# Two-layer encoder with biased attention, retention, LRU, gates and layer normalization

A Trainium2 kernel in Tile, and a series of changes to it. Each change is traced through the code, then its result is given.

The kernel streams weight chunks from DRAM through three `raw` slots on the sync queue and splits each into a rounded high part and a low remainder, so that three float32r matmuls stand in for one full-precision product. Each layer walks a fixed list of weight units. Attention, the LRU, retention and normalization run beside it as Python generators, which `tick` resumes at paced delays. Code order therefore fixes what each engine receives and in which order, and dependency tracking inserts the waits between engines. Large activations share the fifteen slots of `slab`, smaller ones share fourteen `tmp` slots, and matmul results use six PSUM tiles: two `mm`, two `sc`, one `tp` and one `pv`.

## The inputs

The reference program's inputs, by name, type and shape:

~~~text
x_prompt: float32 [1, 512, 1024]
x_sample: float32 [1, 32, 1024]
p_prompt: float32 [2, 1, 512, 256]
p_sample: float32 [2, 1, 32, 256]
cache_k_a: float32 [2, 1, 256, 8, 64]
cache_v_a: float32 [2, 1, 256, 8, 64]
state_ret: float32 [2, 1, 8, 64, 64]
state_conv: float32 [2, 1, 3, 512]
state_lru: float32 [2, 1, 512]
w_in: float32 [2, 1024, 8192]
rel_table: float32 [2, 8, 257]
gn_gain: float32 [2, 512]
conv_w: float32 [2, 4, 512]
conv_b: float32 [2, 512]
w_gate_a: float32 [2, 8, 64, 64]
b_gate_a: float32 [2, 512]
w_gate_x: float32 [2, 8, 64, 64]
b_gate_x: float32 [2, 512]
lru_lambda: float32 [2, 512]
w_branch: float32 [2, 3, 512, 1024]
w_out: float32 [2, 1024, 1024]
ln_gain: float32 [2, 1024]
ln_bias: float32 [2, 1024]
w_ple: float32 [2, 256, 1024]
w_ple_gate: float32 [2, 1024, 1024]
~~~

## The kernel

This version passes the check below. Parts that the changes do not touch are left out, as marked.

~~~python
from contextlib import ExitStack
import numpy as np
import concourse.bass as bass
import concourse.tile as tile
from concourse import mybir
from concourse._compat import with_exitstack
F32 = mybir.dt.float32
F32R = mybir.dt.float32r
AF = mybir.ActivationFunctionType
ALU = mybir.AluOpType
MUL, ADD, SUB = ALU.mult, ALU.add, ALU.subtract
L = 2
D = 1024
NP, NS = 512, 32
N = NP + NS
H2 = N // 2
SPANS = ((0, 288), (288, N))
MM0 = 512 - SPANS[0][1]
TILES = ((0, 128), (128, 256), (256, 288), (288, 416), (416, N))
TILES_OF = ((0, 1, 2), (3, 4))
PAST = 256
HB = 64
ALPHA = float((2 * L) ** 0.25)
EPS = 1e-5
NEG = -1e30
BRANCH = {"A": 0, "B": 1, "C": 2}
COL0 = {"qa": 0, "ka": 512, "va": 1024, "za": 1536, "qb": 2048, "kb": 2560, "vb": 3072, "zb": 3584,
        "xr": 4096, "zc": 4608, "gA": 5120, "gB": 6144, "gC": 7168}
def layer_units():
# ... lines 30 to 35 left out
    for br in "CAB":
        u += [[("z" + br.lower(), t)] for t in range(4)]
        for f in range(8):
            u += [[("g" + br, f)], [("b" + br, f)]]
    u += [[(k, f)] for k in ("wo", "pg") for f in range(8)]
    return u
def blocks_of(kind):
    return 2 if kind == "pl" else 4 if kind[0] == "b" else 8
UNITS = layer_units()
BLOCKS = [(kind, t, k) for g in UNITS for k in range(blocks_of(g[0][0])) for kind, t in g]
NB = len(BLOCKS)
NCH = NB // 8
AT = {k: BLOCKS.index((k, 0, 0)) for k in ("xr", "wg", "pg")}
LEAD = 8
HELD = (6, 2)
WARM = 16
PACE = {
    "turn": 2, "tk": 1, "bc0": 3, "bc1": 4, "x": 5,
    "va0": 5, "va": 3, "step": 8, "attn_end": 9, "at1": 3, "at2": 2, "at3": 3, "sample": 11, "sa1": 4, "sa2": 4,
    "sa3": 3, "lt0": 2, "lt00": 8, "lt1": 8, "lt2": 5, "lt3": 3, "lru0": 3, "lru1": 3, "lru2": 1, "lru3": 3,
    "rope1": 6, "rope2": 5, "rope3": 3, "tok": 2, "kv": 4, "mu": 2, "mu2": 2, "dec": 2, "rs": 2, "y1": 3,
    "y2": 1, "y3": 1, "gn": 8, "gn1": 2, "gn2": 6, "gn3": 2}
VEC = {"va": 0, "tok": 0, "p0": 0, "p1": 0, "pt": 0, "kv": 0, "pv": 1, "yb": 0}
C_ID, C_O64, C_O1K, C_MK = 0, 128, 256, 384
C_COS, C_SIN = 512, 512 + N
C_XQ = C_SIN + N
C_XK = C_XQ + 4 * 128
C_G128, C_G32 = C_XK + 4 * 128, C_XK + 4 * 128 + 4
NC_ = C_G32 + 4
P_CW, P_CB, P_BA, P_BX, P_LAM, P_GN, P_LG, P_LB = 0, 16, 20, 24, 28, 32, 36, 44
P_SC, P_SL = 52, 64
P_S0 = 68
NPAR = P_S0 + 256
def constants():
    c = np.zeros((128, NC_), np.float32)
    c[:, C_ID:C_ID + 128] = np.eye(128)
    c[:64, C_O64:C_O64 + 64] = 1 / 64
    c[64:, C_O64 + 64:C_O64 + 128] = 1 / 64
    c[:, C_O1K:C_O1K + 128] = 1 / 1024
    inv = (np.float32(10000.0) ** (-np.arange(32, dtype=np.float32) / np.float32(32))).astype(np.float32)
    pos = np.concatenate([np.arange(NP), PAST + np.arange(NS)]).astype(np.float32)
    ang = (pos[None, :] * inv[:, None]).astype(np.float32).astype(np.float64)
    c[:, C_COS:C_COS + N] = np.tile(np.cos(ang), (4, 1))
    c[:, C_SIN:C_SIN + N] = np.concatenate([-np.sin(ang), np.sin(ang)] * 2)
    lg = np.log1p(-np.exp2(-5.0 - np.arange(8))).astype(np.float32).astype(np.float64)
    i = np.arange(128)
    c[:, C_MK:C_MK + 128] = i[None, :] >= i[:, None]
    for h in range(8):
        rows = slice(64 * (h % 2), 64 * (h % 2) + 64)
        p = h // 2
        c[rows, C_XQ + p * 128:C_XQ + (p + 1) * 128] = np.exp(lg[h] * (i + 1.0))[None]
        c[rows, C_XK + p * 128:C_XK + (p + 1) * 128] = np.exp(-lg[h] * (i + 1.0))[None]
        c[rows, C_G128 + p] = np.exp(lg[h] * 128.0)
        c[rows, C_G32 + p] = np.exp(lg[h] * 32.0)
    return c
def bc(ap, dims):
    return bass.AP(ap.tensor, ap.offset, [ap.ap[0], *dims])
@with_exitstack
def encoder(ctx: ExitStack, tc, xT, pT, W, RB, KC, VC, PAR, CST, LGB, o_y, o_k, o_v, o_rp, o_rs, o_cv, o_lr):
    nc = tc.nc
    V, S, G, T, Q = nc.vector, nc.scalar, nc.gpsimd, nc.tensor, nc.sync
    pool = lambda name, bufs, **k: ctx.enter_context(tc.tile_pool(name=name, bufs=bufs, **k))
    cp = pool("cp", 1)
    slab = pool("slab", 15)
    wr = pool("wr", 3)
    wp = pool("wp", LEAD // 4 + 2)
    tp_ = pool("tmp", 14)
    sm = pool("sm", 6)
    qs = pool("qs", 1)
    PS = bass.MemoryType.PSUM
    ps_mm = pool("ps_mm", 2, space=PS)
    ps_sc = pool("ps_sc", 2, space=PS)
    ps_tp = pool("ps_tp", 1, space=PS)
    ps_pv = pool("ps_pv", 1, space=PS)
    def sl(name, dt=F32, shape=(128, 4, N)):
        return slab.tile(list(shape), dt, tag="slab", name=name)
    def tmp(name, shape=(128, N)):
        return tp_.tile(list(shape), F32, tag="tmp", name=name)
    def psum(kind):
        if kind == "mm":
            return ps_mm.tile([128, 1024], F32, tag="mm", name="mm")
        return {"sc": ps_sc, "tp": ps_tp, "pv": ps_pv}[kind].tile([128, 512], F32, tag=kind, name=kind)
    cst = cp.tile([128, NC_], F32, name="cst")
    par = [cp.tile([128, NPAR], F32, name=f"par{l}") for l in range(L)]
    eps = cp.tile([128, 1], F32, name="eps")
    sp = cp.tile([128, 2, L, 4], F32, name="sp")
    zero = cp.tile([128, H2], F32R, name="zero")
    mhalf = cp.tile([128, 3], F32, name="mhalf")
    bst = cp.tile([128, L, 5, 3, 6], F32, name="bst")
    lnst = cp.tile([128, L, 2, 15], F32, name="lnst")
    warm = cp.tile([128, 1], F32, name="warm")
    o64 = cp.tile([128, 128], F32R, name="o64")
    ident = cst[:, C_ID:C_ID + 128]
    jobs = []
    clock = [0]
    def add(job, delay=1):
        jobs.append([job, clock[0] + delay])
    def tick():
        clock[0] += 1
        stream()
        for j in list(jobs):
            while j[1] <= clock[0]:
                d = next(j[0], None)
                if d is None:
                    jobs.remove(j)
                    break
                j[1] = clock[0] + d
    def need(env, key):
        while key not in env:
            assert jobs, key
            tick()
    raw, parts, held = {}, {}, {}
    at = {"load": 0, "split": 0, "use": 0, "more": 0}
    def load(pieces=1, between=lambda: None):
        c = at["load"]
        while c in held:
            c += 1
        if c < L * NCH:
            t = wr.tile([128, 8, 128], F32, tag="raw", name="raw")
            raw[c] = t
            for k in range(0, 8, 8 // pieces):
                Q.dma_start(out=t[:, k:k + 8 // pieces, :], in_=W[c // NCH, c % NCH, :, k:k + 8 // pieces, :])
                if k == 0:
                    between()
            at["load"] = c + 1
    def split(n, h, lo, step=4):
        for k in range(0, 4, step):
            t = raw[n // 8][:, n % 8 + k:n % 8 + k + step]
            S.copy(h[:, k:k + step], t)
            V.tensor_tensor(lo[:, k:k + step], t, h[:, k:k + step].bitcast(F32), SUB)
        parts[n // 4] = (h, lo)
    def hold(n):
        held[n // 8] = sl("held", F32R, (128, 2, 8, 128))
        return [[held[n // 8][:, i, k:k + 4] for i in range(2)] for k in range(0, 8, 4)]
    def stream(lead=LEAD):
        while at["split"] < L * NB and at["split"] <= at["use"] + at["more"] + lead:
            n = at["split"]
            kind, f, k = BLOCKS[n % NB]
            if n // 4 not in parts:
                if kind == "wg" or kind == "pg" and f >= HELD[n // NB]:
                    if n % 8 == 0:
                        at["hold"] = hold(n)
                    h, lo = at["hold"][n % 8 // 4]
                else:
                    h = wp.tile([128, 4, 128], F32R, tag="wh", name="wh")
                    lo = wp.tile([128, 4, 128], F32R, tag="wl", name="wl")
                split(n, h, lo, 2 if n < 8 else 4)
                if n % 8 == 4:
                    load()
            at["split"] += 4
    def split_ahead(l):
        for c in range((l + 1) * NCH, (l + 1) * NCH + (AT["xr"] + 16) // 8):
            t = wr.tile([128, 8, 128], F32, tag="raw", name="raw")
            raw[c] = t
            Q.dma_start(out=t, in_=W[c // NCH, c % NCH])
            views = hold(8 * c)
            yield 8
            for i, v in enumerate(views):
                split(8 * c + 4 * i, *v)
                yield 6
    def block(ps, xh, xl, first, last, hfs=(0, 1), n=None):
        if n is None:
            n = at["use"]
            at["use"] += 1
        h, lo = parts[n // 4]
        for i, (w, x) in enumerate(((h, xh), (h, xl), (lo, xh))):
            for hf in hfs:
                a, b = SPANS[hf]
                T.matmul(ps[:, MM0 + a:MM0 + b], lhsT=w[:, n % 4, :], rhs=x[:, a:b],
                         start=first and i == 0, stop=last and i == 2)
    def copy(what, c=0):
        v = VEC[what]
        return V.tensor_copy if v == 1 or v == 2 and c % 2 else S.copy
    def hilo(h, lo, src):
        S.copy(h, src)
        V.tensor_tensor(lo, src, h.bitcast(F32), SUB)
    def busy(n):
        ps = psum("mm")
        for _ in range(n):
            T.matmul(ps[:, :H2], lhsT=zero[:, :128], rhs=zero, start=True, stop=True)
    st = {"xh": [sl("xh", F32R) for _ in range(2)], "xl": [sl("xl", F32R) for _ in range(2)]}
    x0 = [sl("x0") for _ in range(2)]
    ple_in = {}
    def ple_load(l):
        pr = sl("pr")
        ple_in[l] = (pr, sl("phl", F32R))
        for k in range(2):
            Q.dma_start(out=pr[:, k], in_=pT[l, :, k])
    def ple_split(l):
        pr, p2 = ple_in[l]
        for k in range(2):
            hilo(p2[:, k], p2[:, 2 + k], pr[:, k])
    V.memset(zero.bitcast(F32), 0.0)
    busy(WARM)
    V.memset(eps, EPS)
    V.memset(mhalf, -0.5)
    V.memset(lnst, 0.0)
    S.copy(warm, eps)
    load(2, lambda: ple_load(0))
    for k in range(0, 8, 2):
        if k < 4:
            load()
        Q.dma_start(out=x0[k // 4][:, k % 4:k % 4 + 2], in_=xT[:, k:k + 2])
    for l in range(L):
        Q.dma_start(out=par[l], in_=PAR[l])
    def decay_rates():
        t = tmp("rates", (128, 5, L, 4))
        lam, ng, e, z, acc = (t[:, i] for i in range(5))
        for l in range(L):
            V.tensor_copy(lam[:, l], par[l][:, P_LAM:P_LAM + 4])
        stt = V.scalar_tensor_tensor
        steps = [(V.tensor_scalar, ng, lam, -1.0, None, MUL), (V.tensor_tensor, z, lam, ng, ALU.max),
                 (S.activation, e, z, AF.Exp, 0.0, -1.0), (V.tensor_scalar, z, e, 2.0, None, ADD),
                 (V.reciprocal, z, z), (V.tensor_tensor, e, e, z, MUL), (V.tensor_tensor, z, e, e, MUL),
                 (V.tensor_scalar, acc, z, 1.0 / 17, None, MUL)]
# ... lines 251 to 257 left out
    def layer(l, env, nxt):
        pa = par[l]
        def pcol(c, t):
            return pa[:, c + t:c + t + 1]
        def flip(dst, src, c0, rows, eng):
            tp = psum("tp")
            for t in range(4):
                T.transpose(tp[:rows, t * 128:(t + 1) * 128], src[:, t, c0:c0 + rows], ident)
            eng(dst, tp[:rows])
        def tok_steps(src, tok, toks, d):
            for c in range(5):
                flip(tok[:, c] if c < 4 else toks, src, c * 128, 128 if c < 4 else NS, copy("va" if src is env["VA"] else "tok", c))
                yield d
        def bias_loads(p):
            for j in range(2):
                b = tmp("bias", (128, 512))
                Q.dma_start(out=b, in_=RB[l, 2 * p + j])
                env["bias", p, j] = b
        def va_job():
            tok, toks = sl("vatok", shape=(128, 4, 512)), tmp("vatoks", (NS, 512))
            yield from tok_steps(env["VA"], tok, toks, PACE["va"])
            env["vatok"], env["vatoks"] = tok, toks
        def exps(x, sc, b):
            s = sm.tile([128, 4], F32, tag="sst", name="sst")
            V.tensor_tensor_reduce(out=x, in0=sc, in1=b, scale=-1.0, scalar=3e38, op0=ADD, op1=ALU.min,
                                   accum_out=s[:, 0:1])
            S.activation(x, x, AF.Exp, bias=s[:, 0:1], scale=-1.0, accum_out=s[:, 1:2])
            return x, s
        def norm(x, s):
            V.reciprocal(s[:, 2:3], s[:, 1:2])
            V.tensor_scalar(x, x, s[:, 2:3], None, MUL)
        def attn_job():
            while not all(k in env for k in ("vatok", "gates", ("K", 0))):
                yield 2
            env["ya"] = sl("ya")
            env["pvs"] = []
            bias_loads(0)
            yield 4
            for p in range(4):
                while ("K", p) not in env:
                    yield 2
                for j in range(2):
                    G.memset(env["bias", p, j][0:64, 448:512], NEG)
                for qs in ((0, 1), (2,), (3,)):
                    if qs[0] == 2 and p < 3:
                        bias_loads(p + 1)
                    add(attn_step(p, qs))
                    yield PACE["step"]
            yield PACE["attn_end"]
            flush()
            env["ya1"] = True
        def flush():
            while env["pvs"]:
                env["pvs"].pop(0)()
        def attn_step(p, qs):
            QTh, QTl, KTh, KTl = (env[k] for k in ("QTh", "QTl", "KTh", "KTl"))
            flush()
            scs, xs, todo = [psum("sc") for _ in range(2)], [], []
            o = 0
            now = [], []
            for j in range(2):
                xs.append(tmp("sx", (128, 512)))
            for i in qs:
                n = (i + 1) * 128
                for k, (q_, k_) in enumerate(((QTh, KTh), (QTl, KTh), (QTh, KTl))):
                    for j in range(2):
                        r = slice(64 * j, 64 * j + 64)
                        T.matmul(scs[j][:, o:o + n], lhsT=q_[r, p, i * 128:i * 128 + 128], rhs=k_[r, p, :n],
                                 start=k == 0, stop=k == 2)
                for j in range(2):
                    now[j].append((xs[j][:, o:o + n], scs[j][:, o:o + n], env["bias", p, j][:, 512 - n:]))
                o += n
            for j in range(2):
                for a in todo:
                    norm(*a)
                todo = [exps(*a) for a in now[j]]
                yield PACE["at1"]
            for a in todo:
                norm(*a)
            yield PACE["at2"]
            for j in range(2):
                tp = psum("tp")
                for c in range(0, o, 128):
                    T.transpose(tp[:, c:c + 128], xs[j][:, c:c + 128], ident)
                copy("p%d" % j)(xs[j][:, :o], tp[:, :o])
                yield PACE["at3"]
            env["pvs"].append(lambda: attn_pv(p, qs, xs))
        def attn_pv(p, qs, xs):
            if qs[0] == 0:
                env["pv"] = psum("pv")
            pv = env["pv"]
            o = 0
            for i in qs:
                for kt in range(i + 1):
                    for j in range(2):
                        h = 2 * p + j
                        T.matmul(pv[64 * j:64 * j + 64, i * 128:i * 128 + 128],
                                 lhsT=env["vatok"][:, kt, h * 64:h * 64 + 64], rhs=xs[j][:, o:o + 128],
                                 start=kt == 0, stop=kt == i)
                    o += 128
            if qs[-1] == 3:
                copy("pv")(env["ya"][:, p, :NP], pv)
        def sample_loads():
            t = sl("kvc", shape=(128, 4 * N))
            ks = t[:, :4 * (PAST + NS)].rearrange("p (a b) -> p a b", a=4)
            vc = t[:, 4 * (PAST + NS):].rearrange("p (a b) -> p a b", a=2)
            Q.dma_start(out=ks[:, :, :PAST], in_=KC[l])
            Q.dma_start(out=vc, in_=VC[l])
            V.tensor_copy(ks[:, :, PAST:], env["kn"])
            return ks, vc
        def sample_job():
            ks, vc = sample_loads()
            sb = [tmp("sb", (128, PAST + NS)) for _ in range(2)]
            for h in range(8):
                Q.dma_start(out=sb[h % 2][32 * (h // 2):32 * (h // 2) + 32],
                            in_=RB[l, h, 0:NS, 128:128 + PAST + NS])
            while "ya" not in env:
                yield 2
            yield PACE["sample"]
            xs = []
            for j in range(2):
                r = slice(64 * j, 64 * j + 64)
                sc = psum("sc")
                for p in range(4):
                    T.matmul(sc[32 * p:32 * p + 32, :PAST + NS], lhsT=env["qs"][r, p], rhs=ks[r, p],
                             tile_position=(64 * j, 32 * p))
                xs.append(exps(tmp("sx", (128, PAST + NS)), sc[:, :PAST + NS], sb[j]))
                yield PACE["sa1"]
            for x in xs:
                norm(*x)
            yield PACE["sa2"]
            pts = []
            for j in range(2):
                x = xs[j][0]
                tp = psum("tp")
                for kt in range(3):
                    rows = 128 if kt < 2 else NS
                    T.transpose(tp[:rows, kt * 128:(kt + 1) * 128], x[:, kt * 128:kt * 128 + rows], ident)
                x = tmp("PT", (128, 384))
                copy("pt")(x[:, :256], tp[:, :256])
                copy("pt")(x[:NS, 256:], tp[:NS, 256:384])
                pts.append(x)
                yield PACE["sa3"]
            pv = psum("sc")
            for p in range(4):
                for kt in range(3):
                    rows = 128 if kt < 2 else NS
                    for j in range(2):
                        h = 2 * p + j
                        hs = slice(h * 64, h * 64 + 64)
                        T.matmul(pv[64 * j:64 * j + 64, p * 32:p * 32 + 32],
                                 lhsT=vc[:, kt, hs] if kt < 2 else env["vatoks"][:, hs],
                                 rhs=pts[j][:rows, kt * 128 + p * 32:kt * 128 + p * 32 + 32],
                                 start=kt == 0, stop=kt == 2, tile_position=(0, 64 * j))
            V.tensor_copy(env["ya"][:, :, NP:], pv[:, :128].rearrange("p (a b) -> p a b", a=4))
            env["ya2"] = True
        W547 = NP + 3 + NS
        def lru_tile(t):
            if t == 0:
                env["lru"] = [sl("lru_r"), sl("lru_i"), sl("lru_a")]
            R, I, _ = env["lru"]
            xrp = env["xrp"]
            xc = tmp("xc", (128, W547))
            S.activation(xc, xrp[:, t, 0:W547], AF.Identity, scale=pcol(P_CW, t), bias=pcol(P_CB, t))
            for j in range(1, 4):
                V.scalar_tensor_tensor(xc, xrp[:, t, j:j + W547], pcol(P_CW + 4 * j, t), xc, MUL, ADD)
            yield PACE["lt1"]
            xch, xcl = (tp_.tile([128, W547], F32R, tag="tmp", name="xch") for _ in range(2))
            hilo(xch, xcl, xc)
            yield PACE["lt2"]
            for g in range(2):
                w, lo = ([parts[(l * NB + AT["wg"] + g * 4 + t) // 4][i][:, t] for i in range(2)])
                ps = psum("sc"), psum("pv")
                for i, (wg, x) in enumerate(((w, xch), (w, xcl), (lo, xch))):
                    for p_, c0 in ((ps[0], 0), (ps[1], W547 - 274)):
                        T.matmul(p_[:, :274], lhsT=wg, rhs=x[:, c0:c0 + 274], start=i == 0, stop=i == 2)
                d = (I if g else R)[:, t]
                b_ = pcol(P_BX if g else P_BA, t)
                S.activation(d[:, :274], ps[0][:, :274], AF.Sigmoid, bias=b_)
                S.activation(d[:, 274:NP], ps[1][:, 1:NP - 273], AF.Sigmoid, bias=b_)
                S.activation(d[:, NP:], ps[1][:, 274 - NS:274], AF.Sigmoid, bias=b_)
                yield PACE["lt3"]
            G.tensor_tensor(I[:, t, :NP], I[:, t, :NP], xc[:, :NP], MUL)
            G.tensor_tensor(I[:, t, NP:], I[:, t, NP:], xc[:, NP + 3:], MUL)
            if t == 3:
                env["gates"] = True
                add(lru_job())
        def lru_job():
            R, I, A = env["lru"]
            for t in range(4):
                S.activation(A[:, t], R[:, t], AF.Exp, scale=sp[:, 1, l, t:t + 1])
                S.activation(R[:, t], R[:, t], AF.Tanh, scale=sp[:, 0, l, t:t + 1])
                yield PACE["lru0"]
            y = I
            for t in range(4):
                r, a = R[:, t], A[:, t]
                V.scalar_tensor_tensor(r, a, 1.0, r, ADD, MUL)
                V.tensor_scalar(a, r, -1.0, 1.0, MUL, ADD)
                V.scalar_tensor_tensor(r, a, 1.0, r, ADD, MUL)
                yield PACE["lru1"]
            for t in range(4):
                S.activation(R[:, t], R[:, t], AF.Sqrt)
                yield PACE["lru2"]
            for t in range(4):
                G.tensor_tensor(R[:, t], R[:, t], I[:, t], MUL)
                yield PACE["lru3"]
                V.tensor_tensor_scan(y[:, t, :NP], A[:, t, :NP], R[:, t, :NP], 0.0, MUL, ADD)
                V.tensor_tensor_scan(y[:, t, NP:], A[:, t, NP:], R[:, t, NP:], pcol(P_SL, t), MUL, ADD)
            yield 2
            env["yc"] = y
            Q.dma_start(out=o_lr[l, :, :, 0:1], in_=y[:, :, NP - 1:NP])
            Q.dma_start(out=o_lr[l, :, :, 1:2], in_=y[:, :, N - 1:N])
        def rope_tile(key, t, x):
            a = env[key][:, t]
            sw = tmp("swap")
            for b in range(0, 128, 64):
                Q.dma_start(out=sw[b:b + 32], in_=a[b + 32:b + 64])
# ... lines 475 to 486 left out
        def ret_job():
# ... lines 488 to 490 left out
            KB = env["KB"]
# ... lines 492 to 512 left out
            mu = sm.tile([128, 64], F32, tag="mu", name="mu", bufs=1)
# ... lines 514 to 551 left out
            QB = env["QB"]
# ... lines 553 to 562 left out
            yield 2
            def scores(p):
                scs = [psum("sc") for _ in range(2)]
                for c in range(4):
                    cc = slice(c * 128, c * 128 + 128)
                    for j in range(2):
                        r = slice(64 * j, 64 * j + 64)
                        T.matmul(scs[j][:, cc], lhsT=KB[r, p, cc], rhs=QB[r, p, cc])
                return scs
            yield 4
            scs = scores(0)
            for p in range(4):
                inn = []
                for sc in scs:
                    x = tmp("inner", (128, 512))
                    V.tensor_tensor(x.rearrange("p (c i) -> p c i", c=4), sc.rearrange("p (c i) -> p c i", c=4),
                                    bc(mask, [[0, 4], [1, 128]]), MUL)
                    inn.append(x)
                    yield PACE["y1"]
                yield PACE["y2"]
                pv = psum("pv")
                for c in range(1, 4):
                    cc = slice(c * 128, c * 128 + 128)
                    T.matmul(pv[:, cc], lhsT=std[:, (c - 1) * 4 + p], rhs=QB[:, p, cc], start=c == 1, stop=False)
                for c in range(4):
                    cc = slice(c * 128, c * 128 + 128)
                    for j in range(2):
                        h = 2 * p + j
                        T.matmul(pv[64 * j:64 * j + 64, cc], lhsT=vt[:, c, h * 64:h * 64 + 64], rhs=inn[j][:, cc],
                                 start=False, stop=c == 3)
                if p < 3:
                    scs = scores(p + 1)
                copy("yb")(QB[:, p, :NP], pv)
                yield PACE["y3"]
            pv = psum("pv")
            for q in range(4):
                for j in range(2):
                    h = 2 * q + j
                    T.matmul(pv[64 * j:64 * j + 64, q * 32:q * 32 + 32], lhsT=vts[:, h * 64:h * 64 + 64],
                             rhs=ins[:, j, q], start=q == 0, stop=False, tile_position=(0, 64 * j))
            for q in range(4):
                T.matmul(pv[:, q * 32:q * 32 + 32], lhsT=std[:, 12 + q], rhs=QB[:, q, NP:], start=False, stop=q == 3)
            S.copy(QB[:, :, NP:], pv[:, :128].rearrange("p (a b) -> p a b", a=4))
            yield 2
            env["yb_"] = QB
            for t in range(4):
                add(group_norm(t), 1 + PACE["gn"] * t)
        def group_norm(t):
# ... lines 611 to 614 left out
            h, lo = (tp_.tile([128, N], F32R, tag="tmp", name="sqh") for _ in range(2))
# ... lines 616 to 632 left out
        def span(hf):
            return slice(0, N) if hf is None else slice(*SPANS[hf])
        last = l == L - 1
        def rt(f, hf):
            return env["r", f // 4][:, f % 4, span(hf)]
        bs = bst[:, l]
        def turn(ps, c, f0, f1):
            a, b = TILES[c]
            for f in range(f0, f1):
                T.transpose(ps[:b - a, f % 4 * 128:f % 4 * 128 + 128], env["r", f // 4][:, f % 4, a:b], ident)
        def stats(ps, c, i, f0, f1):
            n = TILES[c][1] - TILES[c][0]
            V.bn_stats(bs[:n, c, i], ps[:n, f0 % 4 * 128:(f1 - 1) % 4 * 128 + 128])
        def stats_job(hf, q):
            for c in range(5) if hf is None else TILES_OF[hf]:
                n = TILES[c][1] - TILES[c][0]
                ps = psum("sc")
                turn(ps, c, 4 * q, 4 * q + 4)
                stats(ps, c, q, 4 * q, 4 * q + 4)
                if last:
                    env["tk", c, q] = tmp("tk", (128, 512))
                    S.copy(env["tk", c, q][:n], ps[:n])
                yield PACE["tk"]
            if q:
                add(ln_job(hf), 0)
        def stats_end(t):
            for c in TILES_OF[1]:
                if t == 6:
                    env["tk", c, 1] = psum("tp" if c == 3 else "pv")
                ps = env["tk", c, 1]
                turn(ps, c, *((4, 7) if t == 6 else (7, 8)))
                stats(ps, c, 1 + t % 6, *((4, 7) if t == 6 else (7, 8)))
                yield 0
            if t == 7:
                add(ln_job(1), 0)
        def ln_job(hf):
# ... lines 669 to 683 left out
            AB = []
# ... lines 685 to 692 left out
            A = tmp("lnA")[:, span(hf)]
# ... lines 694 to 712 left out
        def tok_ln(hf, tiles, mv, A, B):
# ... lines 714 to 716 left out
            for q, i, c in work:
                n = TILES[c][1] - TILES[c][0]
                x = env["tk", c, q][:n]
                y = xs[q, i] = tmp("ty", (128, 512))[:n] if hf and q else x
                V.scalar_tensor_tensor(y, x, mv[:n, i, 0:1], gain[:n, q], SUB, MUL)
                if not hf:
                    yield 1
            for q, i, c in work:
                a, b = TILES[c]
                n = b - a
                y = xs[q, i]
                V.scalar_tensor_tensor(y, y, A[:n, i:i + 1], bias[:n, q], MUL, ADD)
                Q.dma_start(out=o_y[a:b, 512 * q:512 * q + 512], in_=y)
                if not hf:
                    yield 1
        KEY = {"ka": "KT", "va": "VA", "qb": "QB", "kb": "KB", "vb": "VB"}
        def evac(kind, t, ps, hf=None):
            pv = ps[:, MM0:MM0 + N]
            if kind in KEY:
                key = KEY[kind]
                if t == 0:
                    env[key] = sl(key)
                d = env[key][:, t]
                if kind == "kb":
                    S.mul(d, pv, 0.125)
                else:
                    S.copy(d, pv)
                if kind == "ka":
                    if t == 0:
# ... lines 746 to 761 left out
            elif kind == "qa":
                if t == 0:
                    env["QTh"], env["QTl"] = sl("QTh", F32R), sl("QTl", F32R)
                    env["qs"], env["kn"] = (qs.tile([128, 4, NS], F32, name=k) for k in ("qs", "kn"))
# ... lines 766 to 800 left out
            elif kind[0] == "b":
# ... lines 802 to 807 left out
                else:
                    V.tensor_tensor(sg, pv, sg, MUL)
                    m = env["m", a][:, b]
                    (V if kind == "bB" and t == 7 else G).tensor_tensor(m, m, sg, ADD)
                    if kind == "bB":
                        if b == 0:
                            env["mh", a], env["ml", a] = sl("mh", F32R), sl("ml", F32R)
                        hilo(env["mh", a][:, b], env["ml", a][:, b], m)
            elif kind == "pl":
                if t % 4 == 0:
                    env["ple", t // 4] = sl("ple")
                S.copy(env["ple", t // 4][:, t % 4], pv)
            elif kind == "wo":
                a, b = t // 4, t % 4
                if b == 0:
                    env["r", a] = sl("r")
                r, xh_, xl_ = env["r", a][:, b], st["xh"][a][:, b], st["xl"][a][:, b]
                V.scalar_tensor_tensor(r, xh_.bitcast(F32), ALPHA, pv, MUL, ADD)
                V.scalar_tensor_tensor(r, xl_.bitcast(F32), ALPHA, r, MUL, ADD)
                hilo(xh_, xl_, r)
            elif kind == "pg":
                if t == 7 and hf and l == L - 1:
                    for _ in gate(t, ps, hf):
                        pass
                else:
                    add(gate(t, ps, hf), 0)
        def gate(t, ps, hf):
            r = rt(t, hf)
            sg = tmp("sg")[:, span(hf)]
            S.activation(sg, ps[:, MM0:MM0 + N][:, span(hf)], AF.Sigmoid)
            yield 1
            V.tensor_tensor(sg, sg, env["ple", t // 4][:, t % 4, span(hf)], MUL)
            V.tensor_tensor(r, r, sg, ADD)
            if t == 3 or t == 7 and not (last and hf):
                yield PACE["turn"]
                add(stats_job(hf, t // 4), 0)
            elif t in (6, 7) and last and hf:
                add(stats_end(t), 2 * (t == 6))
        def by_halves(units, together):
# ... lines 847 to 850 left out
            for hf in range(2):
                for i, (u, k) in enumerate(order):
# ... lines 853 to 858 left out
                    block(pss[u], st["xh"][k // 4][:, k % 4], st["xl"][k // 4][:, k % 4], k == 0, k == 7, (hf,),
                          first + i if hf else None)
                    if not together and k == 7:
                        evac(*units[u], pss[u], hf)
            if together:
                for u, ps in zip(units, pss):
                    evac(*u, ps)
        p2 = ple_in[l][1]
        for group in UNITS:
            kind, t = group[0]
            if kind == "wg":
                at["use"] += 8
                at["more"] = 0
                continue
            if l + 1 < L and kind == "wo" and t == 3:
                add(split_ahead(l))
            if l + 1 == L and kind == "pg" and t == 0:
                env["gb"] = sl("gb", shape=(128, 2048))
                Q.dma_start(out=env["gb"], in_=bass.AP(LGB.tensor, LGB.offset, [[0, 128], [1, 2048]]))
            if l + 1 < L and kind == "pg":
                if t == 0:
                    ple_load(l + 1)
                if t == 2:
                    ple_split(l + 1)
            nk = blocks_of(kind)
            if kind == "pg" and t == HELD[l]:
                by_halves([("pg", f) for f in range(t, 8)], False)
                break
            if l and kind == "xr" and t == 0:
# ... lines 888 to 908 left out
    def x_job(env):
        for k in range(8):
            a, b = k // 4, k % 4
            hilo(st["xh"][a][:, b], st["xl"][a][:, b], x0[a][:, b])
            env["x", k, 0] = env["x", k, 1] = True
            yield 2
        Q.dma_start(out=cst, in_=CST)
        yield 2
        yield from decay_rates()
        S.copy(o64, cst[:, C_O64:C_O64 + 128])
    with tc.manual_schedule():
        envs = [{} for _ in range(L + 1)]
        stream(2)
        ple_split(0)
        add(x_job(envs[0]), PACE["x"])
        for l in range(L):
            layer(l, envs[l], envs[l + 1])
        while jobs:
            tick()
def kernel(**inputs):
    import concourse.bacc as bacc
    from concourse.bass_utils import run_bass_kernel_spmd
    g = {k: np.asarray(v) for k, v in inputs.items()}
    f32 = np.float32
    def feat(a, t):
        a = np.moveaxis(a, -1, 0)
        return np.moveaxis(a.reshape(t, 128, *a.shape[1:]), 0, 1)
    xT = feat(np.concatenate([g["x_prompt"][0], g["x_sample"][0]]), 8)
    pT = np.stack([feat(np.concatenate([g["p_prompt"][l, 0], g["p_sample"][l, 0]]), 2) for l in range(L)])
    W = np.empty((L, NCH, 128, 8, 128), f32)
    for l in range(L):
        for n, (kind, t, k) in enumerate(BLOCKS):
            if kind == "wg":
                W[l, n // 8, :, n % 8] = 0
                for b in range(2):
                    r = slice(64 * b, 64 * b + 64)
                    W[l, n // 8, r, n % 8, r] = g["w_gate_x" if k // 4 else "w_gate_a"][l, 2 * (k % 4) + b]
                continue
            if kind in COL0:
                w, c = g["w_in"][l], COL0[kind] + t * 128
            else:
                c = t * 128
                w = (g["w_branch"][l, BRANCH[kind[1]]] if kind[0] == "b" else
                     g[{"pl": "w_ple", "wo": "w_out", "pg": "w_ple_gate"}[kind]][l])
            W[l, n // 8, :, n % 8] = w[k * 128:k * 128 + 128, c:c + 128]
    idx = np.clip(384 + np.arange(128)[:, None] - np.arange(512)[None], -128, 128) + 128
    RB = np.ascontiguousarray(g["rel_table"][:, :, idx])
    KC = np.stack([feat(g["cache_k_a"][l, 0].reshape(PAST, 512), 4) for l in range(L)])
    VC = np.stack([g["cache_v_a"][l, 0].reshape(2, 128, 512).transpose(1, 0, 2) for l in range(L)])
    PAR = np.empty((L, 128, NPAR), f32)
    for l in range(L):
        put = lambda c, a: PAR[l, :, c:c + a[0].size].__setitem__(slice(None), a.reshape(128, -1))
        for j in range(4):
            put(P_CW + 4 * j, feat(g["conv_w"][l, j], 4))
        for c, k, t in ((P_CB, "conv_b", 4), (P_BA, "b_gate_a", 4), (P_BX, "b_gate_x", 4), (P_LAM, "lru_lambda", 4),
                        (P_GN, "gn_gain", 4), (P_LG, "ln_gain", 8), (P_LB, "ln_bias", 8)):
            put(c, feat(g[k][l], t))
        put(P_SC, feat(g["state_conv"][l, 0], 4))
        put(P_SL, feat(g["state_lru"][l, 0], 4))
        put(P_S0, g["state_ret"][l, 0].reshape(4, 128, 64).transpose(1, 0, 2))
    ins = {"xT": xT, "pT": pT, "W": W, "RB": RB, "KC": KC, "VC": VC, "PAR": PAR, "CST": constants(),
           "LGB": np.stack([g["ln_gain"][L - 1], g["ln_bias"][L - 1]]).astype(f32)}
    outs = {"o_y": (N, D), "o_k": (L, 128, 4, N), "o_v": (L, 128, 4, N), "o_rp": (L, 128, 4, 64),
            "o_rs": (L, 128, 4, 64), "o_cv": (L, 128, 4, 6), "o_lr": (L, 128, 4, 2)}
    nc = bacc.Bacc("TRN2", target_bir_lowering=False, num_devices=1)
    args = []
    for k in ins:
        ins[k] = np.ascontiguousarray(ins[k])
        args.append(nc.dram_tensor(f"in_{k}", ins[k].shape, F32, kind="ExternalInput").ap())
    for k, shape in outs.items():
        args.append(nc.dram_tensor(k, shape, F32, kind="ExternalOutput").ap())
# ... lines 980 to 982 left out
    def tok(a):
        return a.transpose(2, 1, 0).reshape(a.shape[2], -1)
    def both(a, n):
        return [np.stack([tok(a[l][:, :, s]).reshape(1, -1, *n) for l in range(L)])
                for s in (slice(0, a.shape[3] * NP // N), slice(a.shape[3] * NP // N, None))]
# ... lines 988 to 995 left out
~~~

## The check

Each version is built for the chip and then run in the instruction-level simulator with its race detector on. The run must end, and the outputs must be finite and agree with the reference within bounds. A version can fail by a data race (a PSUM bank conflict among them), a semaphore race, a deadlock, NaN or inf, wrong values, a read of memory that it has not written, or a refusal by the build. The simulator fills memory that was never written with NaN and refuses most reads of bytes that still belong to an earlier tile. Tile gives a tile its slot at its first write; tiles of one tag take their slots in the order in which the code first writes them, while other ready work may be reordered; a deadlock over slots is found when the kernel is built.

## Change 1, to the kernel above

~~~diff
--- before.py
+++ after.py
@@ -581,17 +581,15 @@
                     yield PACE["y1"]
                 yield PACE["y2"]
                 pv = psum("pv")
-                for c in range(1, 4):
-                    cc = slice(c * 128, c * 128 + 128)
-                    T.matmul(pv[:, cc], lhsT=std[:, (c - 1) * 4 + p], rhs=QB[:, p, cc], start=c == 1, stop=False)
                 for c in range(4):
                     cc = slice(c * 128, c * 128 + 128)
                     for j in range(2):
                         h = 2 * p + j
                         T.matmul(pv[64 * j:64 * j + 64, cc], lhsT=vt[:, c, h * 64:h * 64 + 64], rhs=inn[j][:, cc],
-                                 start=False, stop=c == 3)
-                if p < 3:
-                    scs = scores(p + 1)
+                                 start=c == 0, stop=False)
+                for c in range(1, 4):
+                    cc = slice(c * 128, c * 128 + 128)
+                    T.matmul(pv[:, cc], lhsT=std[:, (c - 1) * 4 + p], rhs=QB[:, p, cc], start=False, stop=c == 3)
                 copy("yb")(QB[:, p, :NP], pv)
                 yield PACE["y3"]
             pv = psum("pv")
~~~

The change issues the `vt` matmuls of each retention pair before the `std` matmuls, moves the start and stop flags accordingly, and removes the call of `scores` inside the loop. Two things are to be checked: whether the `start=c == 0` matmuls make every column of `pv` begin from an overwrite in both partition halves, and whether `scs` holds pair `p`'s scores whenever `inner` is computed.

`pv` is [128, 512] in fp32, one 2 KiB bank. At c = 0 the `vt` matmul for j = 0 writes partitions 0 to 63 with start set, and the one for j = 1 writes 64 to 127. The Trainium skill, page "PSUM — Partial Sum Buffer", says that such a matmul clears the written bits of the whole bank over its quadrants. So columns 128 to 511 are overwritten by the `vt` matmuls for c = 1 to 3, and the `std` matmuls then add on all 128 partitions. The first place holds.

`scores(p)` multiplies `KB[r, p, cc]` with `QB[r, p, cc]`, and each iteration of the loop multiplies `scs` by the mask into `inner`. The deleted lines held the only call with p + 1. What remains is `scs = scores(0)` before the loop.

At p = 1, 2 and 3 the loop reads the same two `sc` tiles again. They are still held, so the read is legal, but they contain pair 0's products. `vt` for heads 2 to 7 is thus weighted by the scores of heads 0 and 1, and the prompt columns of `QB` come out wrong.

Verdict: it gives wrong values.

Result: the version gave wrong values.

~~~text
output 0 (1, 512, 1024): relative error 4.664e-01 (under 2e-2 is asked for); farthest at (0, 85, 597): -1.8262939453125 for 1.7008765935897827
output 1 (1, 32, 1024): relative error 1.873e-06 (under 2e-2 is asked for); farthest at (0, 22, 673): 0.2110445499420166 for 0.21105819940567017
output 2 (2, 1, 512, 8, 64): relative error 2.255e-01 (under 2e-2 is asked for); farthest at (1, 0, 101, 2, 37): -1.432359218597412 for 1.2838953733444214
output 3 (2, 1, 512, 8, 64): relative error 2.247e-01 (under 2e-2 is asked for); farthest at (1, 0, 70, 6, 3): -1.640548586845398 for 0.5757346153259277
output 4 (2, 1, 32, 8, 64): relative error 9.343e-07 (under 2e-2 is asked for); farthest at (1, 0, 2, 2, 43): 0.6822670698165894 for 0.6822601556777954
[cut]
~~~

## Change 2, to the kernel above

~~~diff
--- before.py
+++ after.py
@@ -48,9 +48,9 @@
 AT = {k: BLOCKS.index((k, 0, 0)) for k in ("xr", "wg", "pg")}
 LEAD = 8
 HELD = (6, 2)
-WARM = 16
+WARM = 14
 PACE = {
-    "turn": 2, "tk": 1, "bc0": 3, "bc1": 4, "x": 5,
+    "turn": 2, "spill": 16, "tk": 1, "bc0": 3, "bc1": 4, "x": 5,
     "va0": 5, "va": 3, "step": 8, "attn_end": 9, "at1": 3, "at2": 2, "at3": 3, "sample": 11, "sa1": 4, "sa2": 4,
     "sa3": 3, "lt0": 2, "lt00": 8, "lt1": 8, "lt2": 5, "lt3": 3, "lru0": 3, "lru1": 3, "lru2": 1, "lru3": 3,
     "rope1": 6, "rope2": 5, "rope3": 3, "tok": 2, "kv": 4, "mu": 2, "mu2": 2, "dec": 2, "rs": 2, "y1": 3,
@@ -103,6 +103,7 @@
     sm = pool("sm", 6)
     qs = pool("qs", 1)
     PS = bass.MemoryType.PSUM
+    dr = pool("dr", 2, space=bass.MemoryType.DRAM)
     ps_mm = pool("ps_mm", 2, space=PS)
     ps_sc = pool("ps_sc", 2, space=PS)
     ps_tp = pool("ps_tp", 1, space=PS)
@@ -132,7 +133,7 @@
         jobs.append([job, clock[0] + delay])
     def tick():
         clock[0] += 1
-        stream()
+        stream(LEAD if clock[0] > 8 else 2)
         for j in list(jobs):
             while j[1] <= clock[0]:
                 d = next(j[0], None)
@@ -224,7 +225,8 @@
     def ple_split(l):
         pr, p2 = ple_in[l]
         for k in range(2):
-            hilo(p2[:, k], p2[:, 2 + k], pr[:, k])
+            for a, b in SPANS if l == 0 and k == 0 else ((0, N),):
+                hilo(p2[:, k, a:b], p2[:, 2 + k, a:b], pr[:, k, a:b])
     V.memset(zero.bitcast(F32), 0.0)
     busy(WARM)
     V.memset(eps, EPS)
@@ -291,6 +293,7 @@
                 yield 2
             env["ya"] = sl("ya")
             env["pvs"] = []
+            env["PT"] = [sl("PT", shape=(128, 4, 512)) for _ in range(2)]
             bias_loads(0)
             yield 4
             for p in range(4):
@@ -311,7 +314,6 @@
                 env["pvs"].pop(0)()
         def attn_step(p, qs):
             QTh, QTl, KTh, KTl = (env[k] for k in ("QTh", "QTl", "KTh", "KTl"))
-            flush()
             scs, xs, todo = [psum("sc") for _ in range(2)], [], []
             o = 0
             now = [], []
@@ -339,24 +341,24 @@
                 tp = psum("tp")
                 for c in range(0, o, 128):
                     T.transpose(tp[:, c:c + 128], xs[j][:, c:c + 128], ident)
-                copy("p%d" % j)(xs[j][:, :o], tp[:, :o])
+                if j == 0 and qs[0] == 0:
+                    flush()
+                c = 0
+                for i in qs:
+                    copy("p%d" % j)(env["PT"][j][:, :i + 1, i * 128:i * 128 + 128],
+                                    tp[:, c:c + 128 * (i + 1)].rearrange("p (a b) -> p a b", b=128))
+                    c += 128 * (i + 1)
                 yield PACE["at3"]
-            env["pvs"].append(lambda: attn_pv(p, qs, xs))
-        def attn_pv(p, qs, xs):
-            if qs[0] == 0:
-                env["pv"] = psum("pv")
-            pv = env["pv"]
-            o = 0
-            for i in qs:
-                for kt in range(i + 1):
-                    for j in range(2):
-                        h = 2 * p + j
-                        T.matmul(pv[64 * j:64 * j + 64, i * 128:i * 128 + 128],
-                                 lhsT=env["vatok"][:, kt, h * 64:h * 64 + 64], rhs=xs[j][:, o:o + 128],
-                                 start=kt == 0, stop=kt == i)
-                    o += 128
             if qs[-1] == 3:
-                copy("pv")(env["ya"][:, p, :NP], pv)
+                env["pvs"].append(lambda: attn_pv(p))
+        def attn_pv(p):
+            pv = psum("pv")
+            for kt in range(4):
+                for j in range(2):
+                    h = 2 * p + j
+                    T.matmul(pv[64 * j:64 * j + 64, kt * 128:], lhsT=env["vatok"][:, kt, h * 64:h * 64 + 64],
+                             rhs=env["PT"][j][:, kt, kt * 128:], start=kt == 0, stop=kt == 3)
+            copy("pv")(env["ya"][:, p, :NP], pv)
         def sample_loads():
             t = sl("kvc", shape=(128, 4 * N))
             ks = t[:, :4 * (PAST + NS)].rearrange("p (a b) -> p a b", a=4)
@@ -729,6 +731,9 @@
                 Q.dma_start(out=o_y[a:b, 512 * q:512 * q + 512], in_=y)
                 if not hf:
                     yield 1
+        def spill(a):
+            Q.dma_start(out=env["pled", a], in_=env.pop(("ple", a)))
+            yield 1
         KEY = {"ka": "KT", "va": "VA", "qb": "QB", "kb": "KB", "vb": "VB"}
         def evac(kind, t, ps, hf=None):
             pv = ps[:, MM0:MM0 + N]
@@ -817,6 +822,9 @@
                 if t % 4 == 0:
                     env["ple", t // 4] = sl("ple")
                 S.copy(env["ple", t // 4][:, t % 4], pv)
+                if t % 4 == 3:
+                    env["pled", t // 4] = dr.tile([128, 4, N], F32, tag="ple%d" % (t // 4), name="pled")
+                    add(spill(t // 4), PACE["spill"])
             elif kind == "wo":
                 a, b = t // 4, t % 4
                 if b == 0:
@@ -870,6 +878,10 @@
                 at["use"] += 8
                 at["more"] = 0
                 continue
+            if kind == "wo" and t == 0:
+                for a in range(2):
+                    env["ple", a] = sl("ple")
+                    Q.dma_start(out=env["ple", a], in_=env["pled", a])
             if l + 1 < L and kind == "wo" and t == 3:
                 add(split_ahead(l))
             if l + 1 == L and kind == "pg" and t == 0:
@@ -918,7 +930,7 @@
         S.copy(o64, cst[:, C_O64:C_O64 + 128])
     with tc.manual_schedule():
         envs = [{} for _ in range(L + 1)]
-        stream(2)
+        stream(1)
         ple_split(0)
         add(x_job(envs[0]), PACE["x"])
         for l in range(L):
~~~

The change gathers each pair's transposed probabilities in `PT` for one wide `attn_pv`, spills the `ple` tiles to DRAM until `wo`, and slows the first weight splits. Two things are to be checked: whether a pair's first copies into `PT` always follow the previous pair's `attn_pv`, and whether the fifteen slots of `slab` suffice, with every release reachable, when `PT` and the reloaded `ple` tiles are first written.

Let c be the tick at which a pair's first step is added. The previous pair's last step was added at c - 8, started at c - 7, and after 14 ticks appends `attn_pv` at c + 7, past its copies into `PT`. The new step starts at c + 1 and reaches its first transposes at c + 1 + 3 + 3 + 2 = c + 9. There `flush()` stands before the copies, so the matmuls reading `PT` are issued first and the overwrite waits for them. A later pair only widens the gap. After the last pair `flush()` comes 8 + 9 = 17 ticks after the add, and the append comes at 15.

In the version it starts from, two `ple` tiles hold `slab` slots from `pl` to `gate`. Now `spill` gives both back 16 ticks after the evacuation, the two `PT` tiles take their place during attention, and the last `attn_pv` precedes `env["ya1"]`. At `wo` the two reloads take the place of `PT`, so the count never rises. Each of these writes waits only on reads and transfers issued before it.

Verdict: it passes the check.

Result: the version passed the check.

## Change 3, to the kernel above

~~~diff
--- before.py
+++ after.py
@@ -48,7 +48,7 @@
 AT = {k: BLOCKS.index((k, 0, 0)) for k in ("xr", "wg", "pg")}
 LEAD = 8
 HELD = (6, 2)
-WARM = 16
+WARM = 14
 PACE = {
     "turn": 2, "tk": 1, "bc0": 3, "bc1": 4, "x": 5,
     "va0": 5, "va": 3, "step": 8, "attn_end": 9, "at1": 3, "at2": 2, "at3": 3, "sample": 11, "sa1": 4, "sa2": 4,
@@ -64,7 +64,8 @@
 NC_ = C_G32 + 4
 P_CW, P_CB, P_BA, P_BX, P_LAM, P_GN, P_LG, P_LB = 0, 16, 20, 24, 28, 32, 36, 44
 P_SC, P_SL = 52, 64
-P_S0 = 68
+P_BXS = 68
+P_S0 = 72
 NPAR = P_S0 + 256
 def constants():
     c = np.zeros((128, NC_), np.float32)
@@ -132,7 +133,7 @@
         jobs.append([job, clock[0] + delay])
     def tick():
         clock[0] += 1
-        stream()
+        stream(LEAD if clock[0] > 8 else 2)
         for j in list(jobs):
             while j[1] <= clock[0]:
                 d = next(j[0], None)
@@ -224,7 +225,8 @@
     def ple_split(l):
         pr, p2 = ple_in[l]
         for k in range(2):
-            hilo(p2[:, k], p2[:, 2 + k], pr[:, k])
+            for a, b in SPANS if l == 0 and k == 0 else ((0, N),):
+                hilo(p2[:, k, a:b], p2[:, 2 + k, a:b], pr[:, k, a:b])
     V.memset(zero.bitcast(F32), 0.0)
     busy(WARM)
     V.memset(eps, EPS)
@@ -414,7 +416,7 @@
         W547 = NP + 3 + NS
         def lru_tile(t):
             if t == 0:
-                env["lru"] = [sl("lru_r"), sl("lru_i"), sl("lru_a")]
+                env["lru"] = [sl(k, shape=(128, 4, W547)) for k in ("lru_r", "lru_i", "lru_a")]
             R, I, _ = env["lru"]
             xrp = env["xrp"]
             xc = tmp("xc", (128, W547))
@@ -422,23 +424,26 @@
             for j in range(1, 4):
                 V.scalar_tensor_tensor(xc, xrp[:, t, j:j + W547], pcol(P_CW + 4 * j, t), xc, MUL, ADD)
             yield PACE["lt1"]
-            xch, xcl = (tp_.tile([128, W547], F32R, tag="tmp", name="xch") for _ in range(2))
-            hilo(xch, xcl, xc)
+            xs = [tp_.tile([128, W547], F32R, tag="tmp", name="xhl") for _ in range(2)]
+            rows = slice(0, 64), slice(64, 128)
+            for b in range(2):
+                S.copy(xs[b][rows[b]], xc[rows[b]])
+            for b in range(2):
+                V.tensor_tensor(xs[b][rows[1 - b]], xc[rows[b]], xs[b][rows[b]].bitcast(F32), SUB)
             yield PACE["lt2"]
-            for g in range(2):
-                w, lo = ([parts[(l * NB + AT["wg"] + g * 4 + t) // 4][i][:, t] for i in range(2)])
+            for b in range(2):
+                n = l * NB + AT["wg"] + 2 * t + b
                 ps = psum("sc"), psum("pv")
-                for i, (wg, x) in enumerate(((w, xch), (w, xcl), (lo, xch))):
+                for i in range(2):
                     for p_, c0 in ((ps[0], 0), (ps[1], W547 - 274)):
-                        T.matmul(p_[:, :274], lhsT=wg, rhs=x[:, c0:c0 + 274], start=i == 0, stop=i == 2)
-                d = (I if g else R)[:, t]
-                b_ = pcol(P_BX if g else P_BA, t)
-                S.activation(d[:, :274], ps[0][:, :274], AF.Sigmoid, bias=b_)
-                S.activation(d[:, 274:NP], ps[1][:, 1:NP - 273], AF.Sigmoid, bias=b_)
-                S.activation(d[:, NP:], ps[1][:, 274 - NS:274], AF.Sigmoid, bias=b_)
+                        T.matmul(p_[:, :274], lhsT=parts[n // 4][i][:, n % 4], rhs=xs[b][:, c0:c0 + 274],
+                                 start=i == 0, stop=i == 1)
+                for d, r, b_ in ((R, rows[b], P_BA), (I, rows[1 - b], P_BXS)):
+                    b_ = pcol(b_, t)[r]
+                    S.activation(d[rows[b], t, :274], ps[0][r, :274], AF.Sigmoid, bias=b_)
+                    S.activation(d[rows[b], t, 274:], ps[1][r, 1:274], AF.Sigmoid, bias=b_)
                 yield PACE["lt3"]
-            G.tensor_tensor(I[:, t, :NP], I[:, t, :NP], xc[:, :NP], MUL)
-            G.tensor_tensor(I[:, t, NP:], I[:, t, NP:], xc[:, NP + 3:], MUL)
+            G.tensor_tensor(I[:, t], I[:, t], xc, MUL)
             if t == 3:
                 env["gates"] = True
                 add(lru_job())
@@ -448,7 +453,7 @@
                 S.activation(A[:, t], R[:, t], AF.Exp, scale=sp[:, 1, l, t:t + 1])
                 S.activation(R[:, t], R[:, t], AF.Tanh, scale=sp[:, 0, l, t:t + 1])
                 yield PACE["lru0"]
-            y = I
+            y = I[:, :, :N]
             for t in range(4):
                 r, a = R[:, t], A[:, t]
                 V.scalar_tensor_tensor(r, a, 1.0, r, ADD, MUL)
@@ -462,7 +467,7 @@
                 G.tensor_tensor(R[:, t], R[:, t], I[:, t], MUL)
                 yield PACE["lru3"]
                 V.tensor_tensor_scan(y[:, t, :NP], A[:, t, :NP], R[:, t, :NP], 0.0, MUL, ADD)
-                V.tensor_tensor_scan(y[:, t, NP:], A[:, t, NP:], R[:, t, NP:], pcol(P_SL, t), MUL, ADD)
+                V.tensor_tensor_scan(y[:, t, NP:], A[:, t, NP + 3:], R[:, t, NP + 3:], pcol(P_SL, t), MUL, ADD)
             yield 2
             env["yc"] = y
             Q.dma_start(out=o_lr[l, :, :, 0:1], in_=y[:, :, NP - 1:NP])
@@ -918,7 +923,7 @@
         S.copy(o64, cst[:, C_O64:C_O64 + 128])
     with tc.manual_schedule():
         envs = [{} for _ in range(L + 1)]
-        stream(2)
+        stream(1)
         ple_split(0)
         add(x_job(envs[0]), PACE["x"])
         for l in range(L):
@@ -939,10 +944,8 @@
     for l in range(L):
         for n, (kind, t, k) in enumerate(BLOCKS):
             if kind == "wg":
-                W[l, n // 8, :, n % 8] = 0
-                for b in range(2):
-                    r = slice(64 * b, 64 * b + 64)
-                    W[l, n // 8, r, n % 8, r] = g["w_gate_x" if k // 4 else "w_gate_a"][l, 2 * (k % 4) + b]
+                ax = [g[a][l, k] for a in ("w_gate_a", "w_gate_x")]
+                W[l, n // 8, :, n % 8] = np.tile(np.concatenate(ax[::-1] if k % 2 else ax, 1), (2, 1))
                 continue
             if kind in COL0:
                 w, c = g["w_in"][l], COL0[kind] + t * 128
@@ -963,6 +966,7 @@
         for c, k, t in ((P_CB, "conv_b", 4), (P_BA, "b_gate_a", 4), (P_BX, "b_gate_x", 4), (P_LAM, "lru_lambda", 4),
                         (P_GN, "gn_gain", 4), (P_LG, "ln_gain", 8), (P_LB, "ln_bias", 8)):
             put(c, feat(g[k][l], t))
+        put(P_BXS, np.roll(feat(g["b_gate_x"][l], 4), 64, 0))
         put(P_SC, feat(g["state_conv"][l, 0], 4))
         put(P_SL, feat(g["state_lru"][l, 0], 4))
         put(P_S0, g["state_ret"][l, 0].reshape(4, 128, 64).transpose(1, 0, 2))
~~~

The change packs both LRU gates of a head into one weight block, stacks high and low parts of `xc` across partition halves, and widens the gate tiles to `W547`. Two things are to be checked: whether weight columns, PSUM rows, `P_BXS` bias rows and output rows agree for both heads, and whether the scans and `y` handle the three columns after `NP` so the sample values stay aligned.

Block `2 * t + b` is one head. For even k its columns are the a gate, then the x gate; for odd k they are reversed, and `np.tile` repeats the 64 input rows. `xs[b]` holds the high part on `rows[b]` and the low part on the other half, so 128 rows contract to weight times both parts. Gate a lands on PSUM `rows[b]` and gate x on `rows[1 - b]`, the very slices that the activations read, and both write `d[rows[b]]`. `np.roll` by 64 puts head b's x bias on `rows[1 - b]`. Each subtraction takes both inputs from `rows[b]`, the equal start quadrant that the Trainium skill asks for under "VectorE: DVE Perf Modes".

The second matmul starts at column 547 - 274 = 273, so `ps[1][r, 1:274]` fills columns 274 to 546. Samples sit at 515 to 546. The second scan reads `A` and `R` from `NP + 3`, 32 columns, and writes `y` at 512 to 543. `R` was multiplied by `I` over the full width before `y`, a view of `I`, is overwritten. The three middle columns of `A` and `R` enter no scan.

Verdict: it passes the check.

Result: the version passed the check.
